# A change to a kernel

A Trainium2 kernel in Tile. Each change is traced through the code before it is run; then its result is given, and at the end why.

## The inputs

From the reference program:

~~~python
D_MODEL = 1024
BATCH = 1
SEQ = 512
DEPTH = 1
GRID_W = 64
CTX_LEN = 256
NA_HEADS = 8
NA_HEAD_DIM = 64
NA_WIDTH = NA_HEADS * NA_HEAD_DIM
NA_KH = 8
NA_KW = 16
NA_QB_W = 16
NA_KB_W = NA_QB_W + NA_KW
NA_NCB = GRID_W // NA_QB_W
HG_HEADS = 4
HG_DK = 128
HG_WIDTH = HG_HEADS * HG_DK
HG_CHUNK = 64
MIX_WIDTH = NA_WIDTH + HG_WIDTH
IN_COLS = 3 * NA_WIDTH + 5 * HG_WIDTH
PEER_HEADS = 8
PEER_NKEYS = 128
PEER_EXPERTS = PEER_NKEYS * PEER_NKEYS
PEER_TOPK = 16
PEER_DQ = 256
PEER_BLOCK = 128
N_MOD = 6
EPS = 1e-6
DEPTH_2 = 2
N_MEM = 256
HEAD_DIM = 64
N_MEM_HEADS = 4
MEM_WIDTH = N_MEM_HEADS * HEAD_DIM
CONV_WIDTH = D_MODEL - MEM_WIDTH
CONV_K = 3
N_Q_HEADS = CONV_WIDTH // HEAD_DIM
N_KV_HEADS = 4
GROUP = N_Q_HEADS // N_KV_HEADS
Q_WIDTH = N_Q_HEADS * HEAD_DIM
KV_WIDTH = N_KV_HEADS * HEAD_DIM
A_PROJ = 3 * CONV_WIDTH + MEM_WIDTH
B_PROJ = Q_WIDTH + MEM_WIDTH
WINDOW = 128
BLOCK = 128
REL_BUCKETS = 32
REL_MAX_DIST = 128
N_A = DEPTH_2 // 2
N_B = DEPTH_2 - N_A
def setup_inputs(seed=0):
    out = dict(first_inputs(seed))
    for name, value in second_inputs(seed + 1).items():
        if name != "x":
            out[name + "_2"] = value
    return out
def setup_inputs(seed=0):
    import zlib
    import numpy as np
    out = dict(_drawn_inputs(seed))
    spreads = {}
    factors = {'b_mod': 3.397,
     'norm1': 3.205,
     'na_rpb': 8.0,
     'hg_lb': 3.259,
     'hg_norm': 4.134,
     'kv_norm_2': 6.553,
     'b_sinks_2': 8.0,
     'mem_norm_2': 8.0}
    for name, (base, spread) in spreads.items():
        noise = np.random.default_rng([zlib.crc32(name.encode()), seed]).standard_normal(out[name].shape)
        drawn = base * np.exp(spread * noise) if base else spread * noise
        out[name] = jnp.asarray(drawn.astype(out[name].dtype))
    for name, factor in factors.items():
        out[name] = (out[name] * factor).astype(out[name].dtype)
    return out
~~~

## The kernel

This version passes the check below. Parts that the changes do not touch are left out, as marked.

~~~python
from contextlib import ExitStack
import numpy as np
import concourse.bass as bass
import concourse.tile as tile
from concourse import mybir
F32 = mybir.dt.float32
FR = mybir.dt.float32r
I32 = mybir.dt.int32
U32 = mybir.dt.uint32
AF = mybir.ActivationFunctionType
OP = mybir.AluOpType
AX = mybir.AxisListType
NEG = -1e30
D = 1024
S = 512
C = 256
KC = D // 128
FF = 2816
AHEAD = 64
REST = 4
PACE = (5.1, 7)
GROUP = 4
WBUFS = 4
LAG = 4
STATE = 3.0
POOL_LEVELS = (1, 4)
ATT_LAG = 2
HD = 1.5
HD0 = 2
CTX_AT = 7
EARLY = (2, 3)
PROJ_LAG = -1
MBUFS = 3
LEVELS = (64, 32, 16, 8, 4, 2, 1)
WINDOWS = ((0, 1, 2, 3), (1, 2, 3, 4), (3, 4, 5, 6), (4, 5, 6, 7))
# ... lines 36 to 41 stand in the diff
        try:
            next(gen)
        except StopIteration as e:
            return e.value
def steps(gen, n):
    for _ in range(n):
        yield next(gen)
def weave(*gens):
    at = [[0.0, i, g] for i, g in enumerate(gens)]
    while at:
        cur = min(at, key=lambda x: (x[0], x[1]))
        try:
            cur[0] += next(cur[2])
        except StopIteration:
            at.remove(cur)
def merge(*gens):
    at = [[0.0, i, g] for i, g in enumerate(gens)]
    out = [None] * len(gens)
    while at:
        cur = min(at, key=lambda x: (x[0], x[1]))
        try:
            d = next(cur[2])
            cur[0] += d
            yield d
        except StopIteration as e:
            out[cur[1]] = e.value
            at.remove(cur)
    return out
class Net:
    def __init__(self, ctx, tc, p):
        self.ctx, self.tc, self.nc, self.p = ctx, tc, tc.nc, p
        self.g = ctx.enter_context(tc.tile_pool(name="g", bufs=1))
        self.ps = ctx.enter_context(tc.tile_pool(name="ps", bufs=8, space=bass.MemoryType.PSUM))
        self.sp = ctx.enter_context(tc.tile_pool(name="sp", bufs=4))
        self.open_pools = {}
        self.low = None
        self.finish = None
    def pool(self, name, side="left", bufs=1):
        es = ExitStack()
        pl = es.enter_context(self.tc.tile_pool(name=name, bufs=bufs, side=side, reuse_waits="tile"))
        self.open_pools[name] = es
        return pl
    def after(self, ins):
        return self.tc.issue_after(ins.ins)
    def shut(self, name):
        self.open_pools.pop(name).close()
    def bank(self):
        return self.ps.tile([128, 512], F32, name="bank")
    def rowb(self, src, n):
        return bass.AP(tensor=src.tensor, offset=src.offset, ap=[[0, 128], [1, n]])
    def mm(self, out, a, b, start, stop):
        return self.nc.tensor.matmul(out, a, b, start=start, stop=stop)
    def mm2(self, out, a, b, start, stop):
        for i in range(2):
            self.mm(out[i * 64:i * 64 + 64], a[:, i * 64:i * 64 + 64], b, start, stop)
    def split(self, pool, src, shape, name, low=None, bufs=None):
        kw = {"bufs": bufs} if bufs else {}
        hi = pool.tile(shape, FR, name=name + "h", **kw)
        self.nc.scalar.activation(hi, src, AF.Copy)
        lo = pool.tile(shape, FR, name=name + "l", **kw)
        (low or self.nc.vector).tensor_tensor(out=lo, in0=src, in1=hi, op=OP.subtract)
        return hi, lo
    def rows2(self, src, k0, c0, n):
        w = self.st.tile([128, 2, 512], F32, name="w", bufs=WBUFS)
        self.nc.sync.dma_start(w[:, :, :n], src[k0 * 128:(k0 + 2) * 128, c0:c0 + n].rearrange("(k p) c -> p k c", p=128))
        return w
    def weights(self, src, k0, c0, n):
        w = self.rows2(src, k0, c0, n)
        hi = self.st.tile([128, 2, 512], FR, name="wh")
        lo = self.st.tile([128, 2, 512], FR, name="wl")
        self.nc.scalar.activation(hi[:, :, :n], w[:, :, :n], AF.Copy)
        (self.low or self.nc.vector).tensor_tensor(out=lo[:, :, :n], in0=w[:, :, :n], in1=hi[:, :, :n], op=OP.subtract)
        return hi, lo
    def proj(self, src, c0, n, moves=(), stats=(), nk=KC):
        bt = [[self.bank() for _ in moves] for _ in range(n // 128)] if moves else []
        bn = [self.bank() for _ in stats]
        for k0 in range(0, nk, 2):
            wh, wl = self.weights(src, k0, c0, n)
            for kk in range(2):
                k = k0 + kk
# ... lines 122 to 133 left out
            yield 6 * (len(bn) * n + n // 128 * sum(hh[0].free_size() for hh, _ in moves)) / 2400
# ... lines 135 to 174 left out
    def unit_rows(self, pool, tiles, eps, ss=None):
# ... lines 176 to 192 left out
    def unit(self, t, eps, bufs=2):
# ... lines 194 to 262 left out
        w = self.st.tile([128, D], F32, name="w", bufs=WBUFS)
        r0 = j * D + n * 128
        nc.sync.dma_start(w, self.p['wmt'][r0:r0 + 128])
        scr = self.mp.tile([128, D], F32, name="mscr")
        nc.vector.scalar_tensor_tensor(scr, w, 1.0, self.crow, op0=OP.mult, op1=OP.mult, accum_out=out)
        nc.vector.tensor_tensor(out=out, in0=out, in1=self.bm[:, j * KC + n:j * KC + n + 1], op=OP.add)
    def mod_load(self, pl, n):
        w = pl.tile([128, KC, 256], F32, name="wm", bufs=MBUFS)
        self.nc.sync.dma_start(w, self.p['wms'][n])
        return w
    def mod_rows(self, pl, w):
        b = self.bank()
        for k in range(KC):
            q = k % 4 * 32
            self.mm(b[q:q + 32, :256], self.ct[:, k], w[:, k], k < 4, k >= 4)
        r = pl.tile([128, 256], F32, name="mr", bufs=4)
        self.nc.scalar.copy(r, b[:, :256])
        return r
    def mod_cols(self, m, n, r):
        b = self.bank()
        for j in range(2):
            self.mm(b[:, 2 * j:2 * j + 2], r[:, j * 128:(j + 1) * 128], self.sel, True, True)
        self.nc.vector.tensor_tensor(out=m[:, n], in0=b[:, :4].rearrange("p (j i) -> p j i", j=2),
                                     in1=self.bm[:, n:n + KC + 1:KC].unsqueeze(2).to_broadcast([128, 2, 2]), op=OP.add)
    def gain_of(self, vec, scale, j, name):
        o = self.g.tile([128, KC], F32, name=name)
        self.nc.vector.scalar_tensor_tensor(o, scale[:, :, j], 1.0, self.gains[:, vec], op0=OP.add, op1=OP.mult)
        return o
    def rows_of(self, vec, name, pool):
        nc = self.nc
        o = pool.tile([128, D], F32, name=name)
        for h in range(2):
            b = self.bank()
            for q in range(4):
                k = h * 4 + q
                dg = pool.tile([128, 128], F32, name="dg", bufs=2)
                nc.vector.tensor_scalar(dg, self.ident, vec[:, k, 0:1], None, op0=OP.mult)
                self.mm(b[:, q * 128:(q + 1) * 128], self.ones, dg, True, True)
            nc.vector.tensor_copy(o[:, h * 512:(h + 1) * 512], b)
        return o
    def mixer(self):
        y = self.pool("y")
        self.Y = y.tile([128, 4, 512], F32, name="Y")
        self.open_stream()
        pj = self.pool("pj")
        hh = pj.tile([128, KC, C + S], FR, name="hh")
        hl = pj.tile([128, KC, C + S], FR, name="hl")
        self.project_setup(pj, hh, hl)
        first = self.proj(self.p['win'], 0, 512, [self.xs])
        for n in self.mix_norm(hh, hl):
            if n > PROJ_LAG and (n - PROJ_LAG) % 2 == 0:
                next(first)
        m = self.pool("mixf", "right")
        self.F = m.tile([128, 2, 6, 512], F32, name="F")
        self.mixn = m = self.pool("mixn", "right")
        self.q2 = m.tile([128, 8, S], FR, name="q2")
        self.k2 = m.tile([128, 8, S + C], FR, name="k2")
        self.ql = m.tile([128, 4, S], FR, name="ql")
        self.V = m.tile([128, 9, 512], F32, name="V")
        weave(self.project_na(first), self.late_mods())
        with self.after(self.last_v):
            self.lower_bounds()
        self.shut("mp")
        na = self.pool("na", "right")
        weave(self.project_f(), self.na_tiles(na))
        self.shut("na")
        self.shut("mixn")
        self.load_bounds()
        with self.after(self.last_exp):
            self.gates()
        m = self.pool("mixi", "right")
        self.I = m.tile([128, 6, 512], F32, name="I")
        self.G = m.tile([128, 4, 512], F32, name="G")
        self.hq = m.tile([128, 4, S], F32, name="hq")
        run(self.project_q())
        self.shut("lbt")
        run(self.project_g())
        hg = self.pool("hg", "right")
        kv = []
        values = self.project_i()
# ... lines 343 to 352 stand in the diff
        with self.after(after):
            return self.nc.scalar.preload_act_table_set("natural_log_exp_and_others")
    def lower_bounds(self):
        nc = self.nc
        x = self.mp.tile([128, 2, 8], F32, name="lbx")
        nc.scalar.dma_start(x, self.p['lb'].rearrange("(i p c) -> p i c", i=2, c=8))
        m = self.mp.tile([128, 2, 8], F32, name="lbm")
        nc.vector.tensor_tensor(out=m[:, 0], in0=x[:, 0], in1=x[:, 1], op=OP.max)
        nc.vector.tensor_tensor(out=x, in0=x, in1=m[:, 0:1].to_broadcast([128, 2, 8]), op=OP.subtract)
        nc.scalar.activation(x, x, AF.Exp)
        nc.vector.tensor_tensor(out=m[:, 0], in0=x[:, 0], in1=x[:, 1], op=OP.add)
        nc.vector.reciprocal(m[:, 0], m[:, 0])
        nc.vector.tensor_tensor(out=m[:, 0], in0=x[:, 0], in1=m[:, 0], op=OP.mult)
        nc.vector.tensor_scalar(m[:, 1], m[:, 0], -1.0, 1.0, op0=OP.mult, op1=OP.add)
        self.Ld = self.tc.dram_tile([2, 1024], F32, name="Ld")
        nc.scalar.dma_start(self.Ld.rearrange("i (p c) -> p i c", c=8), m)
    def load_bounds(self):
        t = self.pool("lbt")
        self.lb, self.om = (t.tile([128, 2, 512], F32, name=n) for n in ("lb", "om"))
        for i, x in enumerate((self.lb, self.om)):
            self.nc.scalar.dma_start(x.rearrange("p d c -> p (d c)"), self.Ld[i].partition_broadcast(128))
    def gates(self):
        nc = self.nc
        for h in range(2):
            for d in range(2):
                f = self.F[:, d, 3 * h:3 * h + 3]
                self.last_sig = nc.scalar.activation(f, f, AF.Sigmoid)
                nc.vector.tensor_tensor(out=f, in0=f, in1=self.om[:, d:d + 1].to_broadcast([128, 3, 512]), op=OP.mult)
                nc.gpsimd.tensor_tensor(out=f, in0=f, in1=self.lb[:, d:d + 1].to_broadcast([128, 3, 512]), op=OP.add)
    def late_mods(self):
        for j, name in ((2, "gt1"), (3, "sh2"), (4, "sc2"), (5, "gt2")):
            t = self.g.tile([128, KC, 1], F32, name=name)
            setattr(self, name, t)
            for k in range(KC):
                self.mod_chunk(j, t[:, k], k)
                yield 3.0
    def mix_norm(self, hh, hl):
        nc, p = self.nc, self.p
        pl = self.pool("mn", "right")
        raw = pl.tile([128, KC, S], F32, name="raw")
        self.mod1 = m = pl.tile([128, KC, 2, 2], F32, name="m")
        self.gain1 = pl.tile([128, KC, 2], F32, name="a1")
        ctx = [pl.tile([128, D], F32, name=f"cx{i}") for i in range(2)]
        for t in range(4):
            nc.sync.dma_start(self.X[:, t], p['x'][t * 128:(t + 1) * 128])
            if t == 0:
                self.cond_cols()
        rows = []
        for t in range(4):
            x = self.X[:, t]
            xh = pl.tile([128, D], F32, name="xh", bufs=2)
            nc.vector.tensor_scalar(xh, x, self.row_rstd(x, 1e-6, pl), None, op0=OP.mult)
            for q in range(2):
                b = self.bank()
                for k in range(4):
                    c0 = (q * 4 + k) * 128
                    nc.tensor.transpose(b[:, k * 128:(k + 1) * 128], xh[:, c0:c0 + 128], self.ident)
                (nc.vector.tensor_copy if q else nc.scalar.copy)(raw[:, q * 4:q * 4 + 4, t * 128:(t + 1) * 128],
                                                                 b.rearrange("p (k t) -> p k t", k=4))
            if t in EARLY:
                rows.append(self.mod_rows(pl, self.mod_load(pl, len(rows))))
        for n in range(KC + 1):
            if len(rows) <= n < KC:
                rows.append(self.mod_rows(pl, self.mod_load(pl, len(rows))))
            if n == CTX_AT:
                for i in range(2):
                    nc.sync.dma_start(ctx[i], p['ctx'][i * 128:(i + 1) * 128])
                self.cond_row()
            if n:
                self.mod_cols(m, n - 1, rows[n - 1])
                self.mix_chunk(pl, n - 1, 0, raw[:, n - 1], hh, hl)
                yield n - 1
        for i in range(2):
            x = ctx[i]
            nc.vector.tensor_scalar(x, x, self.row_rstd(x, 1e-6, pl), None, op0=OP.mult)
        for k in range(KC):
            b = self.bank()
            for i in range(2):
                nc.tensor.transpose(b[:, i * 128:(i + 1) * 128], ctx[i][:, k * 128:(k + 1) * 128], self.ident)
            self.mix_chunk(pl, k, 1, b[:, :C], hh, hl)
# ... lines 433 to 448 left out
    def project_na(self, first):
# ... lines 450 to 454 left out
        b, _ = yield from first
        for j in range(4):
            x = self.F[:, 0, j]
# ... lines 458 to 464 left out
        for h in range(2):
            b, _ = yield from self.proj(w, 512 + h * 256, 256, [xs, self.cs])
# ... lines 467 to 476 left out
        b, bn = yield from self.proj(w, 1024, 512, [xs], self.nat[:2])
        vT = [self.F[:, 0, j] for j in range(4)]
        for t in range(2):
            nc.vector.tensor_copy(self.V[:, t], bn[t])
        for j in range(4):
            self.last_v = nc.scalar.copy(by_block(vT[j]), by_row(b[j][0]))
        for t in range(7):
            o = self.bank()
            for j in range(4):
                js = slice(j * 128, (j + 1) * 128)
                if t < 4:
                    nc.tensor.transpose(o[:, js], vT[j][:, t * 128:(t + 1) * 128], self.ident)
                else:
                    for i in range(2):
                        k = 2 * t - 7 + i
                        self.mm(o[i * 64:i * 64 + 64, js], vT[j][:, k * 64:(k + 1) * 64], self.ident, True, True)
            nc.vector.tensor_copy(self.V[:, t + 2], o)
    def project_f(self):
        for d in range(2):
            yield from self.by_tiles(2048 + d * 512, self.F[:, d], (self.nc.scalar.copy,) * 3)
    def project_i(self):
        yield from self.by_tiles(3072, self.I, (self.nc.scalar.copy, self.nc.vector.tensor_copy, self.nc.scalar.copy))
    def by_tiles(self, c0, out, copies):
        nc, w = self.nc, self.p['win']
        for h in range(2):
            banks = [self.bank() for _ in range(3)]
            for k0 in range(0, KC, 2):
                wh, wl = self.weights(w, k0, c0 + h * 256, 256)
                for kk in range(2):
                    k = k0 + kk
                    for t, (hh, hl) in enumerate(self.nat):
                        o = banks[t // 2][:, t % 2 * 256:t % 2 * 256 + 256]
                        for i, (x, y) in enumerate(((hh, wh), (hh, wl), (hl, wh))):
                            nc.tensor.matmul(o, x[k], y[:, kk, :256], start=k == 0 and i == 0 and t % 2 == 0,
                                             stop=k == KC - 1 and i == 2, skip_group_check=True)
                yield 3.9
            cols = slice(h * 256, h * 256 + 256)
            for i, b in enumerate(banks):
                copies[i](out[:, 2 * i:2 * i + 2, cols], b.rearrange("p (t c) -> p t c", t=2))
    def project_q(self):
        nc = self.nc
        b, _ = yield from self.proj(self.p['win'], 1536, 512, [self.xs])
        for j in range(4):
            s = self.G[:, j]
            (nc.vector.tensor_copy if j % 2 else nc.scalar.copy)(self.hq[:, j], b[j][0])
            self.last_sig = nc.scalar.activation(s, self.hq[:, j], AF.Sigmoid)
            nc.vector.tensor_tensor(out=self.hq[:, j], in0=self.hq[:, j], in1=s, op=OP.mult)
    def project_g(self):
        nc = self.nc
        _, b = yield from self.proj(self.p['win'], 3584, 512, (), self.nat[2:])
        for t in range(4):
            (nc.vector.tensor_copy if t % 2 else nc.scalar.copy)(self.G[:, t], b[t])
        for t in range(4):
            self.last_sig = nc.scalar.activation(self.I[:, t], self.G[:, t], AF.Sigmoid)
            nc.gpsimd.tensor_tensor(out=self.G[:, t], in0=self.G[:, t], in1=self.I[:, t], op=OP.mult)
    def logs(self, d, t, low=None):
        lf = self.hg.tile([128, 512], F32, name="lf")
        self.nc.scalar.activation(lf, self.F[:, d, t], AF.Ln)
        return self.split(self.hg, lf, [128, 512], "lf", low=low, bufs=2)
    def hg_keys_decayed(self, hg, kv):
        nc, p = self.nc, self.p
        self.hg = hg
        tm = hg.tile([128, 2, 128], FR, name="tm")
        tr = hg.tile([128, 512], F32, name="lf")[:, :256].rearrange("p (d t) -> p d t", d=2)
        nc.scalar.dma_start(tr, p['tri'])
        nc.scalar.copy(tm, tr)
        on = hg.tile([128, 2], FR, name="on")
        nc.scalar.copy(on, self.ones[:, :2])
        self.lm = hg.tile([128, 2, 1024], FR, name="lm")
        for d in range(2):
            for i in range(2):
                x = hg.tile([128, 512], F32, name="kd", bufs=2)
                nc.scalar.dma_start(x, p['lvl'][:, d, i * 512:(i + 1) * 512])
                nc.gpsimd.tensor_copy(self.lm[:, d, i * 512:(i + 1) * 512], x)
        self.msk = hg.tile([128, 7, 128], U32, name="msk")
        nc.scalar.dma_start(self.msk, p['msk'])
        self.St = hg.tile([128, 2, 4, 512], F32, name="St")
        for n, d in STATE_ORDER:
            t = SEQS[d][n]
            lh, ll = self.logs(d, t, nc.gpsimd)
# ... lines 557 to 563 stand in the diff
            for h in range(4):
                hs = slice(h * 128, (h + 1) * 128)
                self.mm(bl[:, 2 * h:2 * h + 2], lh[:, hs], on, True, False)
                self.mm(bl[:, 2 * h:2 * h + 2], ll[:, hs], on, False, True)
            dl = hg.tile([128, 8], F32, name="dl", bufs=10)
            self.last_exp = nc.scalar.activation(dl, bl[:, :8], AF.Exp)
            kv.append((kd, dl))
            yield STATE
    def state(self, n, d):
        return self.St[:, d, (3, 0, 1, 2, 3)[n] if d == 0 else (0, 3, 2, 1, 0)[n]]
    def hg_states(self, hg, kv):
        nc = self.nc
        prev = [None, None]
        for (n, d), (kd, dl) in zip(STATE_ORDER, kv):
            t = SEQS[d][n]
            bs = self.bank()
            for h in range(4):
                hs = slice(h * 128, (h + 1) * 128)
                self.mm(bs[:, hs], kd[:, hs], self.I[:, t, hs], True, True)
            dst = self.state(n, d)
            if n == 0:
                nc.vector.tensor_copy(dst, bs)
            else:
                for h in range(4):
                    hs = slice(h * 128, (h + 1) * 128)
# ... lines 589 to 595 stand in the diff
        last = len(units) - 1
        self.ck = {}
        run(self.hg_keys(hc, 0))
# ... lines 599 to 606 stand in the diff
            if i >= 1:
                A = self.hg_pick(ha, banks)
            if i <= last:
                X[i] = self.hg_products(hc, ha, *units[i], E.pop(i))
            else:
                self.shut("hcb")
                self.open_stream()
                wo = self.pool("wo")
                self.gate = self.rows_of(self.gt1, "gt1r", ha)
                self.mix_head(wo)
            if i >= 1:
                self.hg_merge(*units[i - 1], A, X.pop(i - 1)[2])
            if i <= last:
                banks = [self.bank() for _ in range(4)]
                g = [self.hg_scores(hc, *units[i], *X[i], banks)]
                if i + 2 <= last:
                    E[i + 2] = []
                    g.append(self.hg_decays(hc, *units[i + 2], E[i + 2]))
                weave(*g)
                if i % 2 == 0:
                    if i + 2 <= last:
                        keys = self.hg_keys(hc, i // 2 + 1)
                        next(keys)
                elif i + 1 <= last:
                    if i + 3 <= last:
                        self.hg_logs(i // 2 + 2)
                    run(keys)
        self.mix_out(wo)
    def hg_logs(self, c):
        self.ls[c] = [self.logs(d, c + 2) for d in range(2)]
    def hg_keys(self, hc, c):
        nc = self.nc
        k2 = []
        for d in range(2):
            k = hc.tile([128, 512], F32, name="k") if d else self.hg.tile([128, 512], F32, name="kd", bufs=2)
            nc.scalar.activation(k, self.F[:, d, c + 2], AF.Copy, scale=-1.0, bias=1.0)
            k2.append(k)
        yield
        kT = []
        for d, k in enumerate(k2):
            b = self.bank()
            for h in range(4):
                nc.tensor.transpose(b[:, h * 128:(h + 1) * 128], k[:, h * 128:(h + 1) * 128], self.ident)
            kt = hc.tile([128, 4, 128], F32, name=f"kT{d}", bufs=2)
            nc.scalar.copy(kt, b.rearrange("p (h t) -> p h t", h=4))
            kT.append(kt)
        ks = hc.tile([128, 4, 128], F32, name="ks", bufs=2)
        nc.gpsimd.tensor_tensor(out=ks, in0=kT[0], in1=kT[1], op=OP.add)
        self.ck[c] = kT, ks
    def hg_decays(self, hc, c, hp, E):
        nc = self.nc
        ls = self.ls[c]
        yield HD0
        for q in range(2):
            E.append(hc.tile([128, 2, 2, 4, 128], F32, name="E", bufs=4))
            for d in range(2):
                for j in range(2):
                    hs = slice((hp * 2 + j) * 128, (hp * 2 + j + 1) * 128)
                    b = self.bank()
                    for i in range(2):
                        self.mm(b, ls[d][i][:, hs], self.lm[:, d, q * 512:(q + 1) * 512], i == 0, i == 1)
                    self.last_exp = nc.scalar.activation(E[q][:, d, j].rearrange("p l t -> p (l t)"), b, AF.Exp)
                    yield HD
    def hg_products(self, hc, ha, c, hp, E):
        nc = self.nc
        kT = self.ck[c][0]
        KX = hc.tile([128, 2, 7, 128], F32, name="KX", bufs=2)
        QX = hc.tile([128, 2, 7, 128], F32, name="QX", bufs=2)
        q_ = self.hq[:, hp * 2:hp * 2 + 2, c * 128:(c + 1) * 128]
        for l, w in enumerate(LEVELS):
            def half(ap, i):
                return ap.rearrange("p j (b i w) -> p j b i w", i=2, w=w)[:, :, :, i]
            for d in range(2):
                e = E[l // 4][:, d, :, l % 4]
                kt = kT[d][:, hp * 2:hp * 2 + 2]
                one, two = (nc.vector, nc.gpsimd) if l in POOL_LEVELS else (nc.vector, nc.vector)
                one.tensor_tensor(out=half(KX[:, :, l], d), in0=half(e, d), in1=half(kt, d), op=OP.mult)
                two.tensor_tensor(out=half(QX[:, :, l], 1 - d), in0=half(e, 1 - d), in1=half(q_, 1 - d), op=OP.mult)
        qi = ha.tile([128, 2, 2, 128], F32, name="qi", bufs=2)
        nc.gpsimd.tensor_tensor(out=qi, in0=E[1][:, :, :, 3], in1=q_.unsqueeze(1).to_broadcast([128, 2, 2, 128]),
                                op=OP.mult)
        return KX, QX, qi
    def hg_scores(self, hc, c, hp, KX, QX, qi, banks):
        ks = self.ck[c][1]
        q_ = self.hq[:, hp * 2:hp * 2 + 2, c * 128:(c + 1) * 128]
        for n, l in enumerate((7, 0, 1, 2, 3, 4, 5, 6)):
# ... lines 693 to 696 left out
            yield 0.43
# ... lines 698 to 706 left out
    def hg_merge(self, c, hp, A, qi):
# ... lines 708 to 718 left out
        sq = self.hg.tile([128, 512], F32, name="kd", bufs=2)
# ... lines 720 to 729 left out
    def na_tiles(self, na):
# ... lines 731 to 733 left out
        for i in range(len(heads) + 2):
            if i < len(heads):
                P[i] = self.na_scores(na, *heads[i], out)
            yield 1.2
# ... lines 738 to 741 left out
            yield 0.7
# ... lines 743 to 810 left out
    def mix_out(self, wo):
        for k in range(4, 8):
            self.mix_t(k)
        for name in ("hg", "mixi", "mixf"):
# ... lines 815 to 839 left out
    def out_rows(self, w, yh, yl, parts, then, gate=None, nk=KC, first=None):
        st = self.tokens(yh, yl)
        self.ss = self.sp.tile([128, 4, 2], F32, name="ssx")
        for t, b in enumerate(run(first or self.proj(w, 0, 512, (), st, nk))[1]):
            self.add_rows(t, 0, b, gate)
        banks = [self.bank() for _ in range(4)]
        held = []
# ... lines 847 to 872 left out
    def peer(self):
# ... lines 874 to 892 left out
        with self.tc.manual_schedule(engines={mybir.EngineType.PE}):
            weave(self.route(pq, sc), steps(ahead, AHEAD - REST))
        self.shut("pq")
        self.shut("psc")
        run(ahead)
# ... lines 898 to 940 left out
    def queries(self, mv, first):
# ... lines 942 to 950 left out
        for c, n in ((2, 2), (4, 4), (8, 4), (12, 4)):
# ... lines 952 to 955 left out
            keep(c, [b for b, in run(self.proj(p['wq'], c * 128, n * 128, [mv]))[0]])
# ... lines 957 to 969 left out
    def route(self, pq, sc):
# ... lines 971 to 974 left out
        for t in range(5):
# ... lines 976 to 980 left out
            cur = (yield from merge(*gens))[0]
# ... lines 982 to 988 left out
    def topk(self, pq, sc, io):
# ... lines 990 to 992 left out
        for h in range(8):
            for c in range(2):
                tmp = pq.tile([128, 128], F32, name="tmp", bufs=2)
                self.top16(m1[:, h, c], i1[:, h, c], sc[:, h * 2 + c], tmp)
                yield 1.0
# ... lines 998 to 1011 left out
        yield 2.7
        top = pq.tile([128, 8, 16], F32, name="top")
        pos = pq.tile([128, 8, 16], U32, name="pos")
        for h in range(8):
            tmp = pq.tile([128, 128], F32, name="tmp", bufs=2)
            self.top16(top[:, h], pos[:, h], cand[:, h], tmp[:, :50])
            yield 0.6
# ... lines 1019 to 1021 left out
        for h in range(8):
# ... lines 1023 to 1027 left out
            yield 2.7
# ... lines 1029 to 1045 left out
        yield 2.5
        return e1, e2, g.rearrange("p h k -> p (h k)")
    def spread(self, pq, t, e1, e2, g, io):
# ... lines 1049 to 1058 left out
        for q in range(4):
            W = pq.tile([128, 128, 32], F32, name="W", bufs=2)
            for r in range(8):
# ... lines 1062 to 1072 left out
                yield 1.65
# ... lines 1074 to 1100 left out
    def ahead(self, pool, mv):
        for e in range(AHEAD):
            a = self.hidden(pool, e, mv, self.nc.gpsimd)
            self.nc.scalar.dma_start(self.Ad[e], a)
            yield PACE[self.spreading]
# ... lines 1106 to 1167 left out
    def memory_kv(self, i):
        nc, p = self.nc, self.p
        b, _ = run(self.proj(p['wmem'][i], 0, 256, self.mem_mv))
        for j in range(2):
            nc.scalar.copy(self.mk[:, i, j], b[j][0][:, :C])
        _, b = run(self.proj(p['wmem'][i], 256, 256, (), self.mem_st))
# ... lines 1174 to 1186 left out
    def attention(self, pool, units):
        P, T, lag = {}, {}, ATT_LAG
        for i in range(len(units) + lag + 1):
            if i < len(units):
                P[i] = self.att_probs(pool, *units[i]())
            yield 1.4
            if lag <= i < len(units) + lag:
# ... lines 1194 to 1197 left out
            yield 0.8
# ... lines 1199 to 1251 left out
    def conv_layer(self, la, xp):
# ... lines 1253 to 1266 left out
        state = {}
        def getter(t):
            def get():
                if t not in state:
                    bo = self.bank()
                    sm = self.sp.tile([128, 4], F32, name="sm4")
                    state[t] = (bo, sm, lambda: self.normalize(ym[t].rearrange("p (h d) -> p h d", h=4), bo[:, :256], sm, 4))
                return state[t]
            return get
        units = [self.mem_unit(0, t, hp, qm, getter(t)) for t in range(4) for hp in range(2)]
        weave(self.conv(la, mv, cw, yh, yl), self.attention(la, units))
# ... lines 1278 to 1280 left out
    def conv(self, la, mv, cw, yh, yl):
        nc, p = self.nc, self.p
        for j in range(6):
            b, _ = yield from self.proj(p['awin'], j * 384, 384, mv)
# ... lines 1285 to 1296 left out
    def band_layer(self, la):
# ... lines 1298 to 1311 left out
        _, b = run(self.proj(p['wkv'], 256, 256, (), st[0]))
        for t in range(4):
            nc.scalar.copy(V[:, t], b[t][:, :256])
        def queries(g):
            b, _ = yield from self.proj(p['bwq'], g * 256, 256, mv)
            for j in range(2):
                nc.scalar.activation(q[g * 2 + j], b[j][0], AF.Copy, scale=0.125)
        run(queries(0))
        nc.vector.tensor_scalar(sk, sk, -1.0, None, op0=OP.mult)
        state = {}
        def get(t, g):
            if (t, g) not in state:
                state[t, g] = self.bank(), self.sp.tile([128, 4], F32, name="sm4")
            return state[t, g]
        def done(t, g):
            bo, sums = state.pop((t, g))
# ... lines 1328 to 1367 left out
        units = [band_unit(t, g, hp) for g in range(3) for t in range(4) for hp in range(2)]
        units += [self.mem_unit(1, t, hp, q[6:], lambda t=t: get(t, 3) + (lambda: done(t, 3),))
                  for t in range(4) for hp in range(2)]
        att = self.attention(la, units)
        for g in range(3):
            weave(queries(g + 1), steps(att, 16))
        self.shut("kq")
        run(steps(att, 2 * ATT_LAG + 2))
# ... lines 1376 to 1379 left out
        def head():
            for k in range(6):
                self.to_t(ys, slice(k * 128, (k + 1) * 128), yh[:, k], yl[:, k])
                yield 0.9
            yield from steps(first, 3)
        weave(head(), att)
# ... lines 1386 to 1389 left out
    def ffn(self, i):
        nc, p = self.nc, self.p
        lf = self.pool("lf")
# ... lines 1393 to 1397 left out
        b += [x for x, in run(self.proj(p['wgu'][i], 256, 256, mv))[0]]
        for g in range(11):
            if g:
                b = [x for x, in run(self.proj(p['wgu'][i], g * 512, 512, mv))[0]]
# ... lines 1402 to 1509 left out
def kernel(**inputs):
    import concourse.bacc as bacc
    from concourse.bass_utils import run_bass_kernel_spmd
# ... lines 1513 to 1527 left out
~~~

## The check

Each version is built for the chip and then run in the instruction-level simulator with its race detector on. The run must end, and the outputs must be finite and agree with the reference within bounds. A version can fail by a data race, a semaphore race, a deadlock, NaN or inf, wrong values, a read of memory that it has not written, or a refusal by the build. The simulator fills memory that was never written with NaN and refuses most reads of bytes that still belong to an earlier tile. Tile gives a tile its slot at its first write; tiles of one tag take their slots in the order in which the code first writes them, while other ready work may be reordered; a deadlock over slots is found when the kernel is built.

## Change 1, to the kernel above

~~~diff
--- before.py
+++ after.py
@@ -36,6 +36,7 @@
 QLO = lambda nc: nc.gpsimd
 SEQS = ([0, 1, 2, 3, 4], [1, 0, 5, 4, 3])
 STATE_ORDER = [(n, d) for n in range(5) for d in range(2)]
+ST2 = 1.5
 BIAS_OF = (0, 1, 1, 2)
 def run(gen):
     while True:
@@ -343,10 +344,9 @@
         next(values)
         with self.after(self.log_table(self.last_sig)):
             weave(values, self.hg_keys_decayed(hg, kv))
-        self.hg_states(hg, kv)
         self.shut("pj")
         self.shut("st")
-        self.hg_chunks(hg)
+        self.hg_chunks(hg, kv)
     def open_stream(self, splits=2):
         self.st = self.pool("st", bufs=splits)
     def log_table(self, after):
@@ -557,7 +557,7 @@
             b = self.bank()
             self.mm(b, tm[:, d], lh, True, False)
             self.mm(b, tm[:, d], ll, False, True)
-            kd = self.state(n, d) if n < 4 else hg.tile([128, 512], F32, name="kd", bufs=2)
+            kd = self.state(n, d) if n < 4 else self.F[:, d, 0]
             nc.scalar.activation(kd, b, AF.Exp)
             nc.vector.scalar_tensor_tensor(kd, self.F[:, d, t], 1.0, kd, op0=OP.subtract, op1=OP.mult, reverse0=True)
             bl = self.bank()
@@ -589,7 +589,8 @@
                     nc.vector.scalar_tensor_tensor(dst[:, hs], prev[d][:, hs], dl[:, 2 * h:2 * h + 1], bs[:, hs],
                                                    op0=OP.mult, op1=OP.add)
             prev[d] = dst
-    def hg_chunks(self, hg):
+            yield ST2
+    def hg_chunks(self, hg, kv):
         ha = self.pool("hca")
         hc = self.pool("hcb")
         units = [(c, hp) for c in range(4) for hp in range(2)]
@@ -599,8 +600,10 @@
         self.ls = {}
         self.hg_logs(0)
         E = {0: [], 1: []}
-        for i in range(2):
-            run(self.hg_decays(hc, *units[i], E[i]))
+        def decays():
+            for i in range(2):
+                yield from self.hg_decays(hc, *units[i], E[i])
+        weave(self.hg_states(hg, kv), decays())
         X = {}
         self.hg_logs(1)
         for i in range(last + 2):
~~~

### Trace

1. The diff, hunk by hunk.
 - Hunk 1 adds the constant `ST2 = 1.5`.
 - Hunk 2 drops the plain call `self.hg_states(hg, kv)` between the weave and `shut("pj")`, and passes `kv` to `hg_chunks`.
 - Hunk 3 puts the n = 4 `kd` in `self.F[:, d, 0]` instead of tag "kd" (bufs=2) of pool hg.
 - Hunk 4 makes `hg_states` a generator that yields `ST2`, and gives `hg_chunks` the parameter `kv`.
 - Hunk 5 wraps the two startup decays in `decays()` and weaves them with `hg_states`. Touched: PSUM tag "bank", St, F, and tags E, dl, kd.

2. Does the generator run, and run fully? `yield ST2` is at the indentation of `prev[d] = dst`, so it comes once per trip, ten in all. `weave` adds each yielded value to a float. `hg_decays` yields HD0 = 2 and then HD = 1.5 eight times, all numbers. The bare `yield` of `hg_keys` only meets `run` or `next`, not `weave`. States reach 15.0 and decays 2·(2 + 12) = 28.0; `weave` loops `while at`, so both are exhausted before `X = {}`. All ten state steps are emitted.

3. Names: `decays()` closes over `units`, `E`, `hc` and `self`, all bound before the weave. Its `i` is its own local, so the later loop's `i` does not disturb it. `E[0]` and `E[1]` are filled in place, and the pops come later.

4. The new home of `kd`. F is [128, 2, 6, 512] F32, so `self.F[:, d, 0]` is [128, 512] F32, the same shape as a `state` view. It is in SBUF: ScalarE may write it, VectorE may rewrite it, and TensorE may read `kd[:, hs]` as a 128×128 stationary operand with the F32 `self.I`. The operands are legal.

5. Is the old F[:, d, 0] still wanted when n = 4 overwrites it? For d = 0, SEQS is 0,1,2,3,4: t = 0 is read at n = 0, by the Ln in `logs` and by the `scalar_tensor_tensor`. For d = 1, SEQS is 1,0,5,4,3: t = 0 is read at n = 1. STATE_ORDER puts (4,0) and (4,1) last. The step (4,0) reads F[:,0,4] and (4,1) reads F[:,1,3], neither of which is index 0. The write-after-read against those early readers lies within one Tile tile, and Tile generates that wait from its access history.

6. Later readers of F: `hg_logs(c)` calls `self.logs(d, c + 2)`, and `hg_keys` reads `self.F[:, d, c + 2]`. With c from 0 to 3, t is 2 to 5, so index 0 is dead. The body of `hg_merge` is left out in large part; its printed arguments are A and qi. `mixf` is closed only in `mix_out`, well after the weave, so F lives long enough.

7. Why tag "kd" matters: `run(self.hg_keys(hc, 0))` now precedes `hg_states`, and its d = 0 tile takes a "kd" slot. Had both n = 4 tiles stayed there, the two slots would be held until matmuls emitted later. With hunk 3, the earlier users of "kd" are the four lvl staging tiles, each finished by `nc.gpsimd.tensor_copy(self.lm...)`. The `hg_keys` tile therefore waits only on copies already emitted, and no cycle over slots forms.

8. Do the other kept tiles survive the longer wait? `dl` has bufs=10 and exactly ten are made, with no printed later allocation of that tag. The kd of n < 4 live in St: for d = 0 slots 3,0,1,2, for d = 1 slots 0,3,2,1, four distinct each. Nothing between the old call site and the new one writes St: `hg_keys` writes kd, k, kT and ks, while `hg_logs(0)` writes lf, lfh and lfl.

9. State recurrence by hand. (0,0): matmuls read St[:,0,3] into `bs`, then the copy writes St[:,0,3]. (1,0): kd in slot 0 is read, then dst slot 0 = prev slot 3 · dl + bs. (3,0): dst slot 2, prev slot 1. (4,0): kd is F[:,0,0], dst slot 3, prev slot 2; the old slot 3 was consumed at (1,0). For d = 1 the last trip reads F[:,1,0], dst slot 0, prev slot 1. `zip(STATE_ORDER, kv)` keeps the pairing. The arithmetic is the same as before.

10. Matmuls reading `kd` and the following write of dst over the same bytes: matmul on TensorE, then VectorE write. VectorE also reads `bs`, so it is ordered after all four heads' matmuls in the bank; Tile makes these waits.

11. PSUM. `bs` is a fresh bank per trip, written by four start=True matmuls to disjoint columns, each complete in itself. The Trainium skill's PSUM page says that a first matmul clears written bits over its whole bank, not the data; no column accumulates a second time, so that is harmless. Each decay bank is its own group of two with i == 0 as start, and no yield falls between its two matmuls. Eight slots rotate; every trip on either side evacuates its bank before it yields. No unfinished bank is carried across the weave.

12. Tag E: unit 0 takes two and unit 1 takes two, against bufs=4. `hg_decays` reads `self.ls[0]` from both units; `hg_logs(1)` still follows the weave, and with bufs=2 per half its tiles wait only for decays already emitted. `self.ls[0]` comes from `hg_logs(0)` before the weave, and `lm` is complete.

13. The early close of pj and st: does `hg_states` read anything from them? It reads kd (St or F), `self.I` (mixi, closed in `mix_out`), dl and St (hg, closed there too). None is in pj or st. Those two are closed in the order pj then st, as before, and hca and hcb follow on the left side. No tile was added or enlarged, so space is unchanged.

14. Neighbours of the moved work: VectorE state updates now stand among ScalarE Exp calls and TensorE decays, using different tiles. `self.last_exp` is still last set by the decays. The first consumers of the finished states would be merges from i = 1, after the weave, so program order gives them true dependencies.

15. Weighing: no fault was found. The riskiest new access is the n = 4 `kd` in `self.F[:, d, 0]`, closed by `self.logs(d, c + 2)` and `self.F[:, d, c + 2]`, which never return to index 0, and by SEQS, which reads t = 0 no later than n = 1. What remains is the unseen part of `hg_merge`. The forecast is a pass.

Verdict before the run: it passes the check (chance of passing: 92 in 100).

### Result

The version passed the check.

## Why change 1 passed

A near version deadlocked:

~~~text
DeadlockException: Deadlock detected!
Tile dg_4889 (needed by I-4890, InstTensorScalarPtr from kernel.py::300) is waiting for a slot of tag 'dg' (without tag= or offset=, a tile's tag is its name) of pool 'hca' (bufs=2); all of that tag's slots are held by dg_4883, dg_4886.
Tile kd_3790 (needed by I-3791, InstActivation from kernel.py::645) is waiting for a slot of tag 'kd' (without tag= or offset=, a tile's tag is its name) of pool 'hg' (bufs=2); all of that tag's slots are held by kd_3742, kd_3765.
[cut]
~~~

From that version to this one:

~~~diff
--- before.py
+++ after.py
@@ -558,5 +558,5 @@
             self.mm(b, tm[:, d], lh, True, False)
             self.mm(b, tm[:, d], ll, False, True)
-            kd = self.state(n, d) if n < 4 else hg.tile([128, 512], F32, name="kd", bufs=2)
+            kd = self.state(n, d) if n < 4 else self.F[:, d, 0]
             nc.scalar.activation(kd, b, AF.Exp)
             nc.vector.scalar_tensor_tensor(kd, self.F[:, d, t], 1.0, kd, op0=OP.subtract, op1=OP.mult, reverse0=True)
~~~

The easiest place to break was tag "kd" of pool hg, which has two slots. `self.hg_states(hg, kv)` now runs inside `weave(self.hg_states(hg, kv), decays())`, after `run(self.hg_keys(hc, 0))`, and `hg_keys` takes a "kd" tile for d = 0. In the near version both n = 4 tiles came from that tag. Their last readers are the matmuls `self.mm(bs[:, hs], kd[:, hs], ...)` of the n = 4 trips, now written later than the `hg_keys` tile.

The message fits: kd_3790, needed by an InstActivation, waits while kd_3742 and kd_3765 hold both slots. Why the later matmuls could not run first is likely the shared "bank" tag: the transposes of `hg_keys` are first written before the `bs` banks, so those banks queue behind them. The dg_4889 wait is likely a consequence, since the `rows_of` matmuls need banks too.

`self.F[:, d, 0]` takes the n = 4 values out of the tag. SEQS last reads t = 0 at n = 0 and n = 1, and later F readers use `c + 2`, from 2 to 5. In the old kernel the plain `hg_states` call stood before `hg_keys`, so the slots were freed by earlier code. The rule is the stated one, slots given at first write in code order, and the message confirms the block.

On a chip. No chip run of this version is shown, and a pass in the simulator leaves that open.

The trace in hindsight. The forecast was right. Step 7 decided it: it saw that two n = 4 tiles in "kd" would be held until matmuls emitted later, and that hunk 3 removes them. It did not say why those matmuls could not be scheduled first, likely the order of the "bank" tag. Step 6 names only A and qi as the arguments of `hg_merge`, which also takes c and hp. Recounted: four lvl staging tiles, ten `dl`, 15.0 and 28.0 in the weave, and slots 3,0,1,2,3 and 0,3,2,1,0. Steps 6 and 14 rest on left-out lines: the rest of `hg_merge`, and the guess that merges are the first readers of the states. The pass settles in the simulator that neither breaks the check.

To carry over. When a consumer of rotating tiles is moved past another allocation of the same tag, count the slots still held at that allocation and check whether their release is written only later. If a dead region is reused to free the slots, list its last and later readers by index.
